# A change to a kernel

A Trainium2 kernel in Tile for eight cores. Each change is traced through the code before it is run; then its result is given, and at the end why.

## The inputs

From the reference program:

~~~python
D_MODEL = 1024
BATCH = 1
SEQ = 1024
DEPTH = 1
DEC_BATCH = 1
DEC_SEQ = 1024
PAST_LEN = 128
HEAD_DIM = 64
A_HEADS = 8
A_KV = 2
B_HEADS = 8
B_KV = 2
A_WIDTH = A_HEADS * HEAD_DIM
B_WIDTH = B_HEADS * HEAD_DIM
WINDOW = 128
BLOCK = 128
N_META = 16
GRID_W = 64
ROPE_THETA = 10000.0
LN_EPS = 1e-5
RMS_EPS = 1e-6
NEG_INF = -1e30
ALPHA = (2.0 * DEPTH) ** 0.25
BETA = (8.0 * DEPTH) ** -0.25
IN_SPLITS = (A_HEADS * HEAD_DIM, A_KV * HEAD_DIM, A_KV * HEAD_DIM, A_WIDTH,
             B_HEADS * HEAD_DIM, B_KV * HEAD_DIM, B_KV * HEAD_DIM, B_WIDTH,
             D_MODEL, D_MODEL)
D_IN = sum(IN_SPLITS)
kernel_name = "hybrid_window_axial_gqa_encoder"
_drawn_inputs = setup_float32
def setup_float32(seed: int = 0) -> dict:
    key = jax.random.key(0)
    ks = jax.random.split(key, 13)
    f32 = jnp.float32
    return {
        "x_prompt": jax.random.normal(ks[0], (BATCH, SEQ, D_MODEL), f32),
        "x_sample": jax.random.normal(ks[1], (DEC_BATCH, DEC_SEQ, D_MODEL), f32),
        "meta_tokens": jax.random.normal(ks[2], (N_META, D_MODEL), f32),
        "w_in": jax.random.normal(ks[3], (DEPTH, D_MODEL, D_IN), f32) * D_MODEL ** -0.5,
        "attn_a_sink": jax.random.normal(ks[4], (DEPTH, A_HEADS), f32) * 0.5,
        "q_norm_b": 1.0 + 0.02 * jax.random.normal(ks[5], (DEPTH, HEAD_DIM), f32),
        "k_norm_b": 1.0 + 0.02 * jax.random.normal(ks[6], (DEPTH, HEAD_DIM), f32),
        "w_branch_a": jax.random.normal(ks[7], (DEPTH, A_WIDTH, D_MODEL), f32) * (A_WIDTH ** -0.5 * BETA),
        "w_branch_b": jax.random.normal(ks[8], (DEPTH, B_WIDTH, D_MODEL), f32) * (B_WIDTH ** -0.5 * BETA),
        "w_out": jax.random.normal(ks[9], (DEPTH, D_MODEL, D_MODEL), f32) * (D_MODEL ** -0.5 * BETA),
        "ln_gain": 1.0 + 0.02 * jax.random.normal(ks[10], (DEPTH, D_MODEL), f32),
        "ln_bias": 0.02 * jax.random.normal(ks[11], (DEPTH, D_MODEL), f32),
    }
def setup_float32(seed=0):
    import zlib
    import numpy as np
    out = dict(_drawn_inputs(seed))
    spreads = {}
    factors = {'meta_tokens': 8.0,
     'w_in': 4.794,
     'attn_a_sink': 8.0,
     'q_norm_b': 8.0,
     'k_norm_b': 8.0,
     'w_branch_a': 5.43,
     'w_branch_b': 8.0,
     'w_out': 4.8,
     'ln_gain': 2.919,
     'ln_bias': 2.83}
    for name, (base, spread) in spreads.items():
        noise = np.random.default_rng([zlib.crc32(name.encode()), seed]).standard_normal(out[name].shape)
        drawn = base * np.exp(spread * noise) if base else spread * noise
        out[name] = __import__('jax').numpy.asarray(drawn.astype(out[name].dtype))
    for name, factor in factors.items():
        out[name] = (out[name] * factor).astype(out[name].dtype)
    return out
def setup_inputs():
    return {k: jnp.asarray(v).astype(jnp.bfloat16) for k, v in setup_float32(0).items()}
~~~

## The kernel

This version passes the check below. Parts that the changes do not touch are left out, as marked.

~~~python
import math
import numpy as np
import concourse.bass as bass
from concourse import mybir
F32 = mybir.dt.float32
F16 = mybir.dt.float16
BF = mybir.dt.bfloat16
OP = mybir.AluOpType
AF = mybir.ActivationFunctionType
AX = mybir.AxisListType
MESH = ("core_a", "core_b", "hbm")
NEG = -1.0e30
ALPHA = 2.0 ** 0.25
def input_shard_spec():
    return {
        "x_prompt": (None, MESH, None),
        "x_sample": (None, MESH, None),
    }
def _rope_tables():
# ... lines 20 to 25 left out
    tab_a = np.concatenate([ca, ca, -sa, sa], axis=1)
# ... lines 27 to 30 left out
    inv_b = theta ** (-np.arange(0, 32, 2, dtype=np.float64) / 32)
    ar, ac = row[:, None] * inv_b[None, :], col[:, None] * inv_b[None, :]
    cb = np.concatenate([np.cos(ar), np.cos(ar), np.cos(ac), np.cos(ac)], axis=1)
    sb = np.concatenate([-np.sin(ar), np.sin(ar), -np.sin(ac), np.sin(ac)], axis=1)
    return np.concatenate([tab_a, cb, sb], axis=1).astype(np.float16)
def _band_masks():
    q = np.arange(128)[:, None]
    k = np.arange(128)[None, :]
    left = np.where(k >= q, 0.0, NEG)
    right = np.where(k <= q, 0.0, NEG)
    out = np.zeros((8, 128, 400), np.float32)
    for r in range(8):
        out[r, :, 0:128] = left if r > 0 else NEG
        out[r, :, 256:384] = right if r < 7 else NEG
    return out.reshape(8 * 128, 400)
def kernel(tc, ins, outs):
    nc = tc.nc
    pe, dve, act, pool, sp = nc.tensor, nc.vector, nc.scalar, nc.gpsimd, nc.sync
    groups = [list(range(8))]
    rope = _rope_tables()
    t_real = nc.inline_tensor(np.ascontiguousarray(rope[16:]), name="rope_real")
    t_meta = nc.inline_tensor(np.ascontiguousarray(rope[:16]), name="rope_meta")
    t_mask = nc.inline_tensor(_band_masks(), name="band_mask")
    t_eye = nc.inline_tensor(np.eye(128, dtype=np.float32), name="eye")
    w_in = ins["w_in"][0].rearrange("(k p) n -> p k n", p=128)
    w_ba = ins["w_branch_a"][0].rearrange("(k p) n -> p k n", p=128)
    w_bb = ins["w_branch_b"][0].rearrange("(k p) n -> p k n", p=128)
    w_o = ins["w_out"][0].rearrange("(k p) n -> p k n", p=128)
    C_KB, C_VB, C_KA, C_VA, C_ALL = 0, 128, 258, 386, 514
# ... lines 60 to 105 stand in the diff
        recv = [cp.tile([128, 8, C_ALL], F16, name=f"recv{s}") for s in range(2)]
# ... lines 107 to 127 stand in the diff
                for s in range(2):
# ... lines 129 to 138 stand in the diff
            t2 = wp.tile([P, H * 64], F16, name=f"rt2_{tag}")
            t2v = t2[:].rearrange("p (h s e) -> p h s e", h=H, s=2)
            c = tab[0:P, 0:64].unsqueeze(1).to_broadcast([P, H, 64])
            dve.tensor_tensor(o, src.rearrange("p (h d) -> p h d", h=H), c, OP.mult)
            for s in range(2):
                sn = tab[0:P, 64 + s * 32:96 + s * 32].unsqueeze(1).to_broadcast([P, H, 32])
                dve.tensor_tensor(t2v[:, :, s, :], i[:, :, 1 - s, :], sn, OP.mult)
            return t2
        def rope_b(out, src, tab, P, H, tag):
            i = src.rearrange("p (h c s e) -> p h c s e", h=H, c=2, s=2)
            t2 = wp.tile([P, H * 64], F16, name=f"rt2_{tag}")
            t2v = t2[:].rearrange("p (h c s e) -> p h c s e", h=H, c=2, s=2)
            c = tab[0:P, 0:64].unsqueeze(1).to_broadcast([P, H, 64])
            dve.tensor_tensor(out.rearrange("p (h d) -> p h d", h=H), src.rearrange("p (h d) -> p h d", h=H), c, OP.mult)
            sv = tab[0:P, 64:128].rearrange("p (c s e) -> p c s e", c=2, s=2)
            for s in range(2):
                sn = sv[:, :, s, :].unsqueeze(1).to_broadcast([P, H, 2, 16])
# ... lines 156 to 168 stand in the diff
        mT = cp.tile([128, 8, 16], BF, name="mT")
        def do_xt(s):
            t = ps_w("xt_ps", BF, 1024)
            for k in range(8):
                pe.transpose(t[:, k * 128:(k + 1) * 128], x[s][:, k * 128:(k + 1) * 128], eyeb[:])
            v = t[:].rearrange("p (k q) -> p k q", k=8)
            dve.tensor_copy(xT[:, 0:4, s * 128:(s + 1) * 128], v[:, 0:4, :])
            act.copy(xT[:, 4:8, s * 128:(s + 1) * 128], v[:, 4:8, :])
        def do_mt():
            tm = ps_w("xt_ps", BF, 1024)
# ... lines 179 to 189 stand in the diff
            act.copy(raw[:], ps.rearrange("p (a b) -> p a b", a=2)[:, :, 0:128])
            kb = wp.tile([P, 128], F16, name=f"kb_{rt_tag}")
            t2 = rope_b(kb[:], raw[:, 1, :], tabs[1], P, 2, f"k{rt_tag}")
            dve.tensor_tensor(kb[:], kb[:], t2[:], OP.add)
            ka = wp.tile([P, 128], F16, name=f"ka_{rt_tag}")
            t2 = rope_a(ka[:], raw[:, 0, :], tabs[0], P, 2, f"k{rt_tag}")
            dve.tensor_tensor(ka[:], ka[:], t2[:], OP.add)
            dve.tensor_tensor(kb[:].rearrange("p (h d) -> p h d", h=2), kb[:].rearrange("p (h d) -> p h d", h=2),
# ... lines 198 to 204 stand in the diff
            act.copy(pack[s][:, C_VA:C_VA + 128], ps[:, 128:256])
            return ka, kb
        def kv_send(s, ka, kb):
            tp = ps_w("kt_ps", F16, 256)
# ... lines 209 to 220 stand in the diff
                r = slice(g * 64, (g + 1) * 64)
                pool.tensor_copy(kaug[s][g][r, 0:1024].rearrange("p (b k) -> p b k", b=8), recv[s][r, :, C_KB:C_KB + 128])
            for i in range(3):
                pool.tensor_copy(band[s][:, i:i + 1, :], recv[s][:, bass.ds((pid + (7 + i)) % 8, 1), C_KA:C_ALL])
        kmT = cp.tile([128, 2, 16], F16, name="kmT")
        bd = cp.tile([64, 2, 4, 64], F16, name="bd")
        def kv_meta():
            ps = ps_w("kv_ps")
            for k in range(8):
                pe.matmul(ps[0:16, :], lhsT=mT[:, k, :], rhs=wkv[:, k, :], start=(k == 0), stop=(k == 7))
            ka, kb = kv_post(ps[0:16, :], 16, (tabm_a, tabm_k), "m")
            act.copy(vm[:, :, :, 0:64], ps[0:16, :].rearrange("p (a b) -> p a b", a=2)[:, :, 128:256]
                     .rearrange("p a (g d) -> p a g d", g=2))
            return ka, kb
        def meta_finish(ka, kb):
            tp = ps_w("kt_ps", F16, 256)
            pe.transpose(tp[:, 0:16], ka[:], eyeh[0:16, 0:16])
            pe.transpose(tp[:, 16:32], kb[:], eyeh[0:16, 0:16])
            dve.tensor_copy(kmT[:], tp[:, 0:32].rearrange("p (a b) -> p a b", a=2))
            for s in range(2):
                for g in range(2):
                    pool.tensor_copy(kaug[s][g][g * 64:(g + 1) * 64, 1024:1040], kmT[g * 64:(g + 1) * 64, 1, :])
            rep = cp.tile([16, 4, 16], F16, name="rep")
            dve.tensor_copy(rep[:], eyeh[0:16, 0:16].unsqueeze(1).to_broadcast([16, 4, 16]))
            bdm = cp.tile([64, 4], F32, name="bdm")
            dve.tensor_reduce(bdm[:], eye[0:64, 0:64].rearrange("p (j m) -> p j m", j=4), axis=AX.X, op=OP.add)
            ps = ps_w("bd_ps")
            for g in range(2):
                pe.matmul(ps[0:64, g * 64:(g + 1) * 64], lhsT=rep[:].rearrange("p j m -> p (j m)"),
                          rhs=vm[:, 0, g, 0:64], start=(g == 0), stop=True, skip_group_check=True)
# ... lines 251 to 258 stand in the diff
            qr = wp.tile([128, 512], F16, name="qr")
            qp = wp.tile([128, 512], F16, name="qp", bufs=3)
            hd = qr[:].rearrange("p (g j d) -> p g j d", g=2, j=4)
            od = qp[:].rearrange("p (j g d) -> p g j d", g=2, j=4)
            if br == 0:
                t2 = rope_a(qr[:], raw[:], tab_a, 128, 8, "q")
                dve.tensor_tensor(qr[:], qr[:], t2[:], OP.add)
                dve.tensor_scalar(od, hd, 0.125, None, OP.mult)
            else:
# ... lines 268 to 275 stand in the diff
            if br == 0:
                act.copy(qTa[s][:].rearrange("p j q -> p (j q)"), tp[:])
            else:
                act.copy(qaug[s][0][0:64, :], tp[0:64, :])
                dve.tensor_copy(qaug[s][1][64:128, :], tp[64:128, :])
        u = [[cp.tile([128, 512], F16, name=f"u{br}{s}") for s in range(2)] for br in range(2)]
        def do_z(br, s):
            ps = ps_w("z_ps")
            w = (wza, wzb)[br]
            for k in range(8):
                pe.matmul(ps[:], lhsT=xT[:, k, s * 128:(s + 1) * 128], rhs=w[:, k, :], start=(k == 0), stop=(k == 7))
                if k == 3:
                    yield
            th = wp.tile([128, 512], BF, name="zth")
            act.activation(th[:], ps[:], AF.Tanh, scale=0.5)
            dve.scalar_tensor_tensor(u[br][s][:], th[:], 1.0, ps[:], OP.add, OP.mult)
            yield
        tg = cp.tile([128, 16, 256], BF, name="tg")
        wg = []
        def do_gates(c):
            ps = ps_w("g_ps")
            for i in range(2):
                w = wg[(c + i) // 4]
                for k in range(8):
                    pe.matmul(ps[:, i * 256:(i + 1) * 256], lhsT=w[:, k, ((c + i) % 4) * 128:((c + i) % 4 + 1) * 128],
                              rhs=xT[:, k, :], start=(k == 0), stop=(k == 7), skip_group_check=True)
                if i == 0:
                    yield
            act.activation(tg[:, c:c + 2, :].rearrange("p c q -> p (c q)"), ps[:], AF.Tanh, scale=0.5)
            yield
        flip = [0]
        def evac(out, in_):
            flip[0] += 1
            if flip[0] % 2:
                dve.tensor_copy(out, in_)
            else:
                act.copy(out, in_)
        yT = [[cp.tile([128, 4, 128], BF, name=f"yT{br}{s}") for s in range(2)] for br in range(2)]
        def y_tr(br, s, y):
            tp = ps_w("yt_ps", BF, 512)
            for c in range(4):
# ... lines 317 to 323 stand in the diff
            sm = wp.tile([128, 8], F32, name="sma")
            first = [True]
            def scores(j):
                Ss = [ps_w("Sa") for g in range(2)]
                for g in range(2):
                    pe.matmul(Ss[g][:, 0:384], lhsT=qTa[s][g * 64:(g + 1) * 64, j, :], rhs=band[s][g * 64:(g + 1) * 64, :, 0:128],
                              start=True, stop=True, skip_group_check=True)
                for g in range(2):
                    pe.matmul(Ss[g][:, 384:400], lhsT=qTa[s][g * 64:(g + 1) * 64, j, :], rhs=kmT[g * 64:(g + 1) * 64, 0, :],
                              start=False, stop=True, skip_group_check=True)
                for g in range(2):
                    h = g * 4 + j
                    dve.tensor_tensor_reduce(out=Ss[g][:, 0:400], in0=Ss[g][:, 0:400], in1=mask[:], scale=-1.0,
                                             scalar=nsink[:, h:h + 1], op0=OP.add, op1=OP.min, accum_out=nm[:, h:h + 1])
                    act.activation(P[:, j, :, g], Ss[g][:, 0:400], AF.Exp, bias=nm[:, h:h + 1], scale=-1.0,
                                   accum_out=sm[:, h:h + 1])
            def trans(j):
                tp = ps_w("pt_ps")
                for b in range(3):
                    pe.transpose(tp[:, b * 128:(b + 1) * 128], P32[:, j, b * 128:(b + 1) * 128], eye[:])
                pt = wp.tile([128, 3, 128, 2], F16, name="pta")
                evac(pt[:].rearrange("p b q g -> p (b q g)").bitcast(F32), tp[:, 0:384])
                return pt
            def pv(j, pt):
                for g in range(2):
                    h = g * 4 + j
                    for b in range(3):
                        pe.matmul(O[:, h * 64:(h + 1) * 64], lhsT=pt[:, b, :, g],
# ... lines 352 to 355 left out
            yield
            scores(1)
            yield
            pts = {}
            for j in range(4):
                pts[j] = trans(j)
                yield
                if j + 2 < 4:
                    scores(j + 2)
                    yield
                if j >= 1:
                    pv(j - 1, pts[j - 1])
                    yield
# ... lines 369 to 371 left out
            dve.tensor_tensor(es[:], nm[:], sinkf[:], OP.add)
            act.activation(es[:], es[:], AF.Exp)
            dve.tensor_tensor(sm[:], sm[:], es[:], OP.add)
# ... lines 375 to 377 left out
            yield
            tp = ps_w("mt_ps", F32, 128)
            pe.transpose(tp[0:64, :], pm[:], eye[:])
            mt = wp.tile([64, 128, 2], F16, name="mt")
            evac(mt[:].bitcast(F32).rearrange("p a b -> p (a b)"), tp[0:64, :])
            yield
            for g in range(2):
                pe.matmul(O[:, g * 256:(g + 1) * 256], lhsT=mt[:, :, g],
                          rhs=bd[:, g, :, :].rearrange("p j d -> p (j d)"),
                          start=False, stop=True, skip_group_check=True)
            y = wp.tile([128, 512], BF, name="y")
            t = wp.tile([128, 512], F16, name="yt")
            dve.tensor_tensor(t[:].rearrange("p (h d) -> p h d", h=8), O[:].rearrange("p (h d) -> p h d", h=8),
                              rc[:].unsqueeze(2).to_broadcast([128, 8, 64]), OP.mult)
            dve.tensor_tensor(y[:], t[:], u[0][s][:], OP.mult)
            yield
            yield
            y_tr(0, s, y)
            yield
        def b_max(s):
            mx = wp.tile([128, 8, 3], F32, name="mxb")
            mss = [ps_w("ms_ps", F32, 64) for g in range(2)]
            for j in range(4):
                for g in range(2):
                    pe.matmul(mss[g][:, j * 16:(j + 1) * 16], lhsT=qaug[s][g][g * 64:(g + 1) * 64, j * 128:(j + 1) * 128],
                              rhs=kmT[g * 64:(g + 1) * 64, 1, :], start=(j == 0), stop=True, skip_group_check=True)
            for g in range(2):
                dve.tensor_reduce(mx[:, g * 4:(g + 1) * 4, 2:3].rearrange("p j o -> p (j o)"),
                                  mss[g][:].rearrange("p (j m) -> p j m", j=4), axis=AX.X, op=OP.max)
            yield
            for j in range(4):
                for half in range(2):
                    Ss = [ps_w("Sb") for g in range(2)]
                    for g in range(2):
                        pe.matmul(Ss[g][:], lhsT=qaug[s][g][g * 64:(g + 1) * 64, j * 128:(j + 1) * 128],
                                  rhs=recv[s][g * 64:(g + 1) * 64, half * 4:(half + 1) * 4, C_KB:C_KB + 128],
                                  start=True, stop=True)
                    for g in range(2):
                        h = g * 4 + j
                        dve.tensor_reduce(mx[:, h, half:half + 1], Ss[g][:], axis=AX.X, op=OP.max)
                    yield
            nv = nmx[s][:].rearrange("p (j c) -> p j c", j=4)
            for g in range(2):
                dve.tensor_reduce(nv[:, :, 64 - 64 * g], mx[:, g * 4:(g + 1) * 4, :], axis=AX.X, op=OP.max, negate=True)
            yield
            ps = ps_w("nm_ps")
            for j in range(4):
                pe.matmul(ps[0:68, j * 128:(j + 1) * 128], lhsT=nmx[s][:, j * 68:(j + 1) * 68], rhs=eyeh[:],
                          start=(j == 0), stop=True, skip_group_check=True)
            dve.tensor_copy(qaug[s][0][64:68, :], ps[64:68, :])
# ... lines 428 to 434 stand in the diff
                for j in range(4):
                    rhs = vm[:, 1, g, :] if b == 8 else recv[s][:, b, C_VB + g * 65:C_VB + (g + 1) * 65]
                    pe.matmul(O[g][:, j * 65:(j + 1) * 65], lhsT=pt[0:n, j * 128:(j + 1) * 128], rhs=rhs,
                              start=(b == 8 and j == 0), stop=True, skip_group_check=True)
            y = wp.tile([128, 512], BF, name="y")
            t = wp.tile([128, 512], F16, name="yt")
            def fin(g):
                v = O[g][:, 0:260].rearrange("p (j c) -> p j c", j=4)
                rc = wp.tile([128, 4], F32, name="rcb")
                dve.reciprocal(rc[:], v[:, :, 64])
                c = slice(g * 256, (g + 1) * 256)
                dve.tensor_tensor(t[:, c].rearrange("p (h d) -> p h d", h=4), v[:, :, 0:64],
                                  rc[:].unsqueeze(2).to_broadcast([128, 4, 64]), OP.mult)
                dve.tensor_tensor(y[:, c], t[:, c], u[1][s][:, c], OP.mult)
# ... lines 449 to 454 stand in the diff
                pt = wp.tile([128, 512], F16, name="ptb", bufs=6)
                act.activation(pt[0:n, :], ps[0:n, :], AF.Exp)
                todo.append((g, b, pt))
                if len(todo) > 3:
                    g_, b_, p_ = todo.pop(0)
                    pv(g_, b_, p_)
                    if b_ == 7:
                        fin(g_)
                yield
            for g_, b_, p_ in todo:
                pv(g_, b_, p_)
                yield
            fin(1)
            yield
            yield
            y_tr(1, s, y)
            yield
        def tail(s):
            mg = wp.tile([128, 8, 128], BF, name="mg")
            for c in range(0, 8, 4):
                us = []
                for br, w in ((0, wba), (1, wbb)):
                    ps = ps_w("u_ps")
                    for i in range(4):
                        for k in range(4):
                            pe.matmul(ps[:, i * 128:(i + 1) * 128], lhsT=w[:, k, (c + i) * 128:(c + i + 1) * 128],
                                      rhs=yT[br][s][:, k, :], start=(k == 0), stop=(k == 3), skip_group_check=True)
                    m = wp.tile([128, 4, 128], BF, name=f"m{br}")
                    dve.scalar_tensor_tensor(m[:], tg[:, br * 8 + c:br * 8 + c + 4, s * 128:(s + 1) * 128], 1.0,
                                             ps[:].rearrange("p (c q) -> p c q", c=4), OP.add, OP.mult)
                    us.append(m)
                    yield
                dve.tensor_tensor(mg[:, c:c + 4, :], us[0][:], us[1][:], OP.add)
            v = wp.tile([128, 1024], F32, name="v", bufs=1)
            st = wp.tile([128, 2, 6], F32, name="st")
            for n in range(2):
                ps = ps_w("o_ps")
                for k in range(8):
                    pe.matmul(ps[:], lhsT=mg[:, k, :], rhs=wo[n][:, k, :], start=(k == 0), stop=(k == 7))
                    if k == 3:
                        yield
                dve.scalar_tensor_tensor(v[:, n * 512:(n + 1) * 512], x[s][:, n * 512:(n + 1) * 512], 4.0 * ALPHA, ps[:], OP.mult, OP.add)
                dve.bn_stats(st[:, n, :], v[:, n * 512:(n + 1) * 512])
                yield
            mv = wp.tile([128, 2], F32, name="mv")
            dve.bn_aggr(mv[:], st[:].rearrange("p a b -> p (a b)"))
            ve = wp.tile([128, 1], F32, name="ve")
            dve.tensor_scalar(ve[:], mv[:, 1:2], 16.0e-5, None, OP.add)
            rs = wp.tile([128, 1], F32, name="lrs")
            pool.tensor_tensor(rs[:], ve[:], mhalf[:, 0:1], OP.pow)
            o = wp.tile([128, 2, 512], BF, name="o", bufs=1)
            og = [cp.tile([128, 8, 512], BF, name=f"og{s}{n}", tag="wt", bufs=9) for n in range(2)]
            with tc.collective(replica_groups=groups, shared_outs=[og[0][:], og[1][:]], sems=2) as cc:
                for n in range(2):
                    c = slice(n * 512, (n + 1) * 512)
                    dve.scalar_tensor_tensor(v[:, c], v[:, c], mv[:, 0:1], lng[:, 0, c], OP.subtract, OP.mult)
                    dve.scalar_tensor_tensor(o[:, n, :], v[:, c], rs[:, 0:1], lng[:, 1, c], OP.mult, OP.add)
                    inc = cc.remote_dma_broadcast_einops(og[n][:], o[:, n, :], remote_sem=cc.sems[n], repeat="R p c -> S p R c")
                    cc.wait_inc(cc.sems[n], inc, acquire=[og[n][:]])
# ... lines 514 to 587 stand in the diff
~~~

## The check

Each version is built for the chip and then run in the instruction-level simulator with its race detector on. The run must end, and the outputs must be finite and agree with the reference within bounds. A version can fail by a data race, a semaphore race, a deadlock, NaN or inf, wrong values, a read of memory that it has not written, or a refusal by the build. The simulator fills memory that was never written with NaN and refuses most reads of bytes that still belong to an earlier tile. Tile gives a tile its slot at its first write; tiles of one tag take their slots in the order in which the code first writes them, while other ready work may be reordered; a deadlock over slots is found when the kernel is built.

## Change 1, to the kernel above

~~~diff
--- before.py
+++ after.py
@@ -60,46 +60,45 @@
     with tc.sbuf_pool(name="const", bufs=1) as cp, \
             tc.sbuf_pool(name="work", bufs=2) as wp, \
             tc.psum_pool(name="ps", bufs=1) as pp:
+        E = mybir.EngineType
+        order = tc.manual_schedule(engines={E.PE, E.Pool, E.SP, E.DVE, E.Activation})
+        order.__enter__()
+        SYNC = mybir.DependencyInfo(mybir.DependencyClass.Sync, mybir.DependencyReason.DATA)
+        warm = cp.tile([128, 512], BF, name="warm")
+        dve.memset(warm[:], 0.0)
         x = [cp.tile([128, 1024], BF, name=f"x{s}") for s in range(2)]
-        sp.dma_start(out=x[0][:], in_=ins["x_prompt"][0])
         eye = cp.tile([128, 128], F32, name="eye_sb")
         act.dma_start(out=eye[:], in_=t_eye[:, :])
-        pid_a = act.partition_id()
+        sp.dma_start(out=x[0][:], in_=ins["x_prompt"][0])
         pid = pool.partition_id()
+        act.dma_start(out=x[1][:], in_=ins["x_sample"][0])
         wkv = cp.tile([128, 8, 512], BF, name="wkv", tag="wt", bufs=9)
         for i in range(2):
-            sp.dma_start(out=wkv[:, i * 4:(i + 1) * 4, 0:256], in_=w_in[:, i * 4:(i + 1) * 4, 512:768])
-            sp.dma_start(out=wkv[:, i * 4:(i + 1) * 4, 256:512], in_=w_in[:, i * 4:(i + 1) * 4, 1792:2048])
-            if i == 0:
-                act.dma_start(out=x[1][:], in_=ins["x_sample"][0])
+            for c, n0 in ((0, 512), (256, 1792)):
+                sp.dma_start(out=wkv[:, i * 4:(i + 1) * 4, c:c + 256], in_=w_in[:, i * 4:(i + 1) * 4, n0:n0 + 256])
         rt = cp.tile([128, 256], F16, name="rt")
-        act.dma_start(out=rt[:], in_=t_real[bass.ds(pid_a * 128, 128), :])
+        pool.dma_start(out=rt[:], in_=t_real[bass.ds(pid * 128, 128), :])
         gains = cp.tile([128, 2, 64], BF, name="gains")
+        act.dma_start(out=gains[:, 1, :], in_=ins["k_norm_b"][0].partition_broadcast(128))
         act.dma_start(out=gains[:, 0, :], in_=ins["q_norm_b"][0].partition_broadcast(128))
-        act.dma_start(out=gains[:, 1, :], in_=ins["k_norm_b"][0].partition_broadcast(128))
         xm = cp.tile([16, 1024], BF, name="xm")
         act.dma_start(out=xm[:], in_=ins["meta_tokens"][:, :])
         rtm = cp.tile([16, 256], F16, name="rtm")
-        act.dma_start(out=rtm[:], in_=t_meta[:, :])
+        pool.dma_start(out=rtm[:], in_=t_meta[:, :])
         def wtile(name, src, k, n, after=None):
             t = cp.tile([128, k, n], BF, name=name, tag="wt", bufs=9)
             d = sp.dma_start(out=t[:], in_=src)
             if after is not None:
                 tc.add_manual_dep(d.ins, after.ins.name, SYNC, reason="weights behind the exchange")
             return t
-        SYNC = mybir.DependencyInfo(mybir.DependencyClass.Sync, mybir.DependencyReason.DATA)
         wqb = wtile("wqb", w_in[:, :, 1280:1792], 8, 512)
         wqa = wtile("wqa", w_in[:, :, 0:512], 8, 512)
         sink = cp.tile([128, 8], BF, name="sink")
-        act.dma_start(out=sink[:], in_=ins["attn_a_sink"][0].partition_broadcast(128))
+        sp.dma_start(out=sink[:], in_=ins["attn_a_sink"][0].partition_broadcast(128))
         mask = cp.tile([128, 400], F32, name="mask")
-        act.dma_start(out=mask[:], in_=t_mask[bass.ds(pid_a * 128, 128), :])
-        wzb = wtile("wzb", w_in[:, :, 2048:2560], 8, 512)
-        wza = wtile("wza", w_in[:, :, 768:1280], 8, 512)
+        pool.dma_start(out=mask[:], in_=t_mask[bass.ds(pid * 128, 128), :])
         eyeb = cp.tile([128, 128], BF, name="eyeb")
-        dve.tensor_copy(eyeb[:], eye[:])
         eyeh = cp.tile([128, 128], F16, name="eyeh")
-        dve.tensor_copy(eyeh[:], eye[:])
         mhalf = cp.tile([128, 8], F32, name="mhalf")
         dve.memset(mhalf[:], -0.5)
         pack = [cp.tile([128, C_ALL], F16, name=f"pack{s}") for s in range(2)]
@@ -107,21 +106,23 @@
         kaug = [[cp.tile([128, 1040], F16, name=f"kaug{s}{g}") for g in range(2)] for s in range(2)]
         qaug = [[cp.tile([128, 512], F16, name=f"qaug{s}{g}") for g in range(2)] for s in range(2)]
         nmx = [cp.tile([128, 276], F16, name=f"nmx{s}") for s in range(2)]
-        for s in range(2):
-            for g in range(2):
-                pool.memset(pack[s][:, C_VB + g * 65 + 64:C_VB + g * 65 + 65], 1.0)
-            pool.memset(kaug[s][0][64:68, :], 1.0)
-            pool.memset(kaug[s][1][0:64, :], 0.0)
-            pool.memset(kaug[s][1][0:4, :], 1.0)
-            pool.memset(qaug[s][1][0:64, :], 0.0)
-            pool.memset(nmx[s][:], 0.0)
         vm = cp.tile([16, 2, 2, 65], F16, name="vm")
-        pool.memset(vm[:], 1.0)
+        scr = cp.tile([128, 1], F32, name="scr")
+        def set_constants():
+            for s in range(2):
+                for g in range(2):
+                    dve.memset(pack[s][:, C_VB + g * 65 + 64:C_VB + g * 65 + 65], 1.0)
+                dve.memset(kaug[s][0][64:68, :], 1.0)
+                dve.memset(kaug[s][1][0:64, :], 0.0)
+                dve.memset(kaug[s][1][0:4, :], 1.0)
+                dve.memset(qaug[s][1][0:64, :], 0.0)
+                dve.memset(nmx[s][:], 0.0)
+            dve.memset(vm[:], 1.0)
         def swap_b(ap):
             return ap.rearrange("p (c s e) -> p c s e", c=2, s=2)
-        def make_tables(src, P, name):
+        def make_tables(src, P, name, which=(1, 0)):
             out = [src[0:P, 0:128]]
-            for g in range(2):
+            for g in which:
                 tb = cp.tile([P, 128], F16, name=f"tb{g}_{name}")
                 pool.tensor_tensor(tb[:, 0:64], src[0:P, 128:192], gains[0:P, g, :], OP.mult)
                 gs, ss, ds_ = (swap_b(a) for a in (gains[0:P, g, :], src[0:P, 192:256], tb[:, 64:128]))
@@ -129,10 +130,8 @@
                     pool.tensor_tensor(ds_[:, :, s, :], ss[:, :, s, :], gs[:, :, 1 - s, :], OP.mult)
                 out.append(tb)
             return out
-        tab_a, tab_q, tab_k = make_tables(rt, 128, "r")
-        tabm_a, _, tabm_k = make_tables(rtm, 16, "m")
         def ps_w(name, dt=F32, n=512):
-            return pp.tile([128, n], dt, name=name, tag="w", bufs=6)
+            return pp.tile([128, n], dt, name=name, tag="w", bufs=5)
         def rope_a(out, src, tab, P, H, tag):
             o = out.rearrange("p (h d) -> p h d", h=H)
             i = src.rearrange("p (h s e) -> p h s e", h=H, s=2)
@@ -156,13 +155,13 @@
                 dve.tensor_tensor(t2v[:, :, :, s, :], i[:, :, :, 1 - s, :], sn, OP.mult)
             return t2
         def rstd_of(ps, P, H, extra_scale, tag):
+            f = 1.0 / (64.0 * extra_scale * extra_scale)
             sq = wp.tile([P, H * 64], BF, name=f"sq_{tag}")
-            act.activation(sq[:], ps, AF.Square)
+            act.activation(sq[:], ps, AF.Square, scale=f ** 0.5)
             ss = wp.tile([P, H], F32, name=f"ss_{tag}")
             dve.tensor_reduce(ss[:], sq[:].rearrange("p (h d) -> p h d", h=H), axis=AX.X, op=OP.add)
-            f = 1.0 / (64.0 * extra_scale * extra_scale)
-            dve.tensor_scalar(ss[:], ss[:], f, 1e-6 * 64.0 * f, OP.mult, OP.add)
             rs = wp.tile([P, H], F32, name=f"rs_{tag}")
+            dve.tensor_scalar(ss[:], ss[:], 1e-6 * 64.0 * f, None, OP.add)
             pool.tensor_tensor(rs[:], ss[:], mhalf[0:P, 0:H], OP.pow)
             return rs
         xT = cp.tile([128, 8, 256], BF, name="xT")
@@ -179,11 +178,9 @@
             for k in range(8):
                 pe.transpose(tm[:, k * 16:(k + 1) * 16], xm[:, k * 128:(k + 1) * 128], eyeb[0:16, 0:16])
             dve.tensor_copy(mT[:], tm[:, 0:128].rearrange("p (k q) -> p k q", k=8))
-        def proj(s, w, name):
-            ps = ps_w(name)
-            for k in range(8):
+        def proj(ps, s, w, ks=range(8)):
+            for k in ks:
                 pe.matmul(ps[:], lhsT=xT[:, k, s * 128:(s + 1) * 128], rhs=w[:, k, :], start=(k == 0), stop=(k == 7))
-            return ps
         def kv_post(ps, P, tabs, rt_tag):
             rs = rstd_of(ps[:, 256:384], P, 2, 1.0, f"k{rt_tag}")
             raw = wp.tile([P, 2, 128], F16, name=f"kraw_{rt_tag}")
@@ -198,7 +195,8 @@
                               rs[:].unsqueeze(2).to_broadcast([P, 2, 64]), OP.mult)
             return ka, kb
         def kv_real(s):
-            ps = proj(s, wkv, "kv_ps")
+            ps = ps_w("kv_ps")
+            proj(ps, s, wkv)
             ka, kb = kv_post(ps[:], 128, (tab_a, tab_k), "r")
             act.copy(pack[s][:, C_VB:C_VB + 130].rearrange("p (g d) -> p g d", g=2)[:, :, 0:64],
                      ps[:, 384:512].rearrange("p (g d) -> p g d", g=2))
@@ -209,12 +207,12 @@
             pe.transpose(tp[:, 0:128], kb[:], eyeh[:])
             pe.transpose(tp[:, 128:256], ka[:], eyeh[:])
             dve.tensor_copy(pack[s][:, C_KB:C_KB + 128], tp[:, 0:128])
-            last = dve.tensor_copy(pack[s][:, C_KA:C_KA + 128], tp[:, 128:256])
+            dve.tensor_copy(pack[s][:, C_KA:C_KA + 128], tp[:, 128:256])
             with tc.collective(replica_groups=groups, shared_outs=[recv[s][:]], sems=1) as cc:
                 (r_,) = cc.sems
                 inc = cc.remote_dma_broadcast_einops(recv[s][:], pack[s][:], remote_sem=r_, repeat="R p c -> S p R c")
                 cc.wait_inc(r_, inc, acquire=[recv[s][:]])
-            return last
+            return pool.memset(scr[:], 0.0)
         band = [cp.tile([128, 3, 256], F16, name=f"band{s}") for s in range(2)]
         def unpack(s):
             for g in range(2):
@@ -251,8 +249,11 @@
             for j in range(4):
                 dve.tensor_scalar(bd[:, :, j, :], ps[0:64, 0:128].rearrange("p (g d) -> p g d", g=2), bdm[:, j:j + 1], None, OP.mult)
         qTa = [cp.tile([128, 4, 128], F16, name=f"qTa{s}") for s in range(2)]
-        def q_proj(br, s):
-            ps = proj(s, (wqa, wqb)[br], "q_ps")
+        def q_proj(br, s, out):
+            ps = ps_w("q_ps")
+            proj(ps, s, (wqa, wqb)[br], range(0, 4))
+            yield
+            proj(ps, s, (wqa, wqb)[br], range(4, 8))
             rs = rstd_of(ps[:], 128, 8, 0.125, "q") if br else None
             raw = wp.tile([128, 512], F16, name="qraw")
             act.copy(raw[:], ps[:])
@@ -268,8 +269,10 @@
                 t2 = rope_b(qr[:], raw[:], tab_q, 128, 8, "q")
                 dve.tensor_tensor(qr[:], qr[:], t2[:], OP.add)
                 dve.tensor_tensor(od, hd, rs[:].rearrange("p (g j) -> p g j", g=2).unsqueeze(3).to_broadcast([128, 2, 4, 64]), OP.mult)
-            return qp
-        def q_tr(br, s, qp):
+            out[br, s] = qp
+            yield
+        def q_tr(br, s):
+            qp = qps[br, s]
             tp = ps_w("qt_ps", F16, 512)
             for j in range(4):
                 pe.transpose(tp[:, j * 128:(j + 1) * 128], qp[:, j * 128:(j + 1) * 128], eyeh[:])
@@ -317,7 +320,7 @@
                 pe.transpose(tp[:, c * 128:(c + 1) * 128], y[:, c * 128:(c + 1) * 128], eyeb[:])
             evac(yT[br][s][:].rearrange("p c q -> p (c q)"), tp[:])
         def attn_a(s):
-            O = pp.tile([128, 512], F32, name="O", tag="O", bufs=2)
+            O = pp.tile([128, 512], F32, name="O", tag="O", bufs=3)
             P = wp.tile([128, 4, 400, 2], F16, name="Pa", bufs=1)
             P32 = P[:].rearrange("p j c g -> p (j c g)").bitcast(F32).rearrange("p (j c) -> p j c", j=4)
             nm = wp.tile([128, 8], F32, name="nma")
@@ -428,7 +431,7 @@
             act.copy(qaug[s][1][0:4, :], ps[0:4, :])
             yield
         def b_pv(s):
-            O = [pp.tile([128, 512], F32, name="O", tag="O", bufs=2) for g in range(2)]
+            O = [pp.tile([128, 512], F32, name="O", tag="O", bufs=3)]
             todo = []
             def pv(g, b, pt):
                 n = 16 if b == 8 else 128
@@ -449,6 +452,8 @@
             units = [(g, b) for g in range(2) for b in (8, 0, 1, 2, 3, 4, 5, 6, 7)]
             for i, (g, b) in enumerate(units):
                 n = 16 if b == 8 else 128
+                if i == 9:
+                    O.append(pp.tile([128, 512], F32, name="O", tag="O", bufs=3))
                 r = slice(0, 68) if g == 0 else slice(0, 128)
                 ps = ps_w("St")
                 pe.matmul(ps[0:n, :], lhsT=kaug[s][g][r, b * 128:b * 128 + n], rhs=qaug[s][g][r, :], start=True, stop=True)
@@ -514,74 +519,76 @@
             for n in range(2):
                 sp.dma_start(out=outs[s][0].rearrange("(r p) c -> p r c", r=8)[:, :, n * 512:(n + 1) * 512], in_=og[n][:])
             yield
-        E = mybir.EngineType
-        fill = []
-        def filler(n=1):
-            while n > 0 and fill:
+        def mix(*parts):
+            live = [[0, n, g] for g, n in parts]
+            while live:
+                p = min(live, key=lambda e: e[0] / e[1])
+                p[0] += 1
                 try:
-                    next(fill[0])
-                    n -= 1
+                    next(p[2])
                 except StopIteration:
-                    fill.pop(0)
-        def run(gen, per=1, every=1):
-            for i, _ in enumerate(gen):
-                if i % every == 0:
-                    filler(per)
-        def drain():
-            while fill:
-                filler()
-        with tc.manual_schedule(engines={E.PE, E.Pool, E.SP}):
-            do_xt(0)
-            k0 = kv_real(0)
-            do_xt(1)
-            k1 = kv_real(1)
-            qb0 = q_proj(1, 0)
-            kv_send(0, *k0)
-            qa0 = q_proj(0, 0)
-            last = kv_send(1, *k1)
-            for i in range(4):
-                wg.append(wtile(f"wg{i}", w_in[:, :, 2560 + i * 512:2560 + (i + 1) * 512], 8, 512, last))
-            wba = wtile("wba", w_ba, 4, 1024, last)
-            wbb = wtile("wbb", w_bb, 4, 1024, last)
-            wo = [wtile(f"wo{i}", w_o[:, :, i * 512:(i + 1) * 512], 8, 512, last) for i in range(2)]
-            lng = cp.tile([128, 2, 1024], BF, name="lng")
-            sp.dma_start(out=lng[:, 0, :], in_=ins["ln_gain"][0].partition_broadcast(128))
-            sp.dma_start(out=lng[:, 1, :], in_=ins["ln_bias"][0].partition_broadcast(128))
-            nsink = cp.tile([128, 8], F32, name="nsink")
-            dve.tensor_scalar(nsink[:], sink[:], -1.0, None, OP.mult)
-            sinkf = cp.tile([128, 8], F32, name="sinkf")
-            dve.tensor_copy(sinkf[:], sink[:])
-            q_tr(1, 0, qb0)
-            do_mt()
-            km = kv_meta()
-            qb1 = q_proj(1, 1)
-            q_tr(0, 0, qa0)
-            meta_finish(*km)
-            qa1 = q_proj(0, 1)
-            q_tr(1, 1, qb1)
-            unpack(0)
-            fill.extend([do_z(1, 0), do_z(0, 0), do_z(1, 1), do_z(0, 1)])
-            filler(2)
-            q_tr(0, 1, qa1)
-            fill.extend([do_gates(c) for c in range(0, 16, 2)])
-            run(b_max(0), 2)
-            unpack(1)
-            def zip_run(a, b, per, fper):
-                done = [False, False]
-                gens = [a, b]
-                while not all(done):
-                    for k in range(2):
-                        for _ in range(per[k]):
-                            if not done[k]:
-                                try:
-                                    next(gens[k])
-                                except StopIteration:
-                                    done[k] = True
-                    filler(fper)
-            zip_run(b_pv(0), attn_a(0), (2, 1), 0)
-            fill.append(tail(0))
-            run(b_max(1), 2)
-            zip_run(b_pv(1), attn_a(1), (2, 1), 1)
-            drain()
-            for _ in tail(1):
+                    live.remove(p)
+        def seq(*gens):
+            for g in gens:
+                yield from g
+        def done(*gens):
+            for _ in seq(*gens):
                 pass
+        qps = {}
+        dps = ps_w("warm_ps")
+        for i in range(7):
+            pe.matmul(dps[:], lhsT=warm[:, 0:128], rhs=warm[:], start=True, stop=True)
+        eyeb = cp.tile([128, 128], BF, name="eyeb")
+        dve.tensor_copy(eyeb[:], eye[:])
+        dve.tensor_copy(eyeh[:], eye[:])
+        do_xt(0)
+        do_xt(1)
+        tab_a, tab_k, tab_q = make_tables(rt, 128, "r")
+        set_constants()
+        k0 = kv_real(0)
+        k1 = kv_real(1)
+        qb0 = q_proj(1, 0, qps)
+        next(qb0)
+        kv_send(0, *k0)
+        done(qb0)
+        qb1 = q_proj(1, 1, qps)
+        next(qb1)
+        sent = kv_send(1, *k1)
+        wzb = wtile("wzb", w_in[:, :, 2048:2560], 8, 512, sent)
+        wza = wtile("wza", w_in[:, :, 768:1280], 8, 512, sent)
+        for i in range(4):
+            wg.append(wtile(f"wg{i}", w_in[:, :, 2560 + i * 512:2560 + (i + 1) * 512], 8, 512, sent))
+        wba = wtile("wba", w_ba, 4, 1024, sent)
+        wbb = wtile("wbb", w_bb, 4, 1024, sent)
+        wo = [wtile(f"wo{i}", w_o[:, :, i * 512:(i + 1) * 512], 8, 512, sent) for i in range(2)]
+        lng = cp.tile([128, 2, 1024], BF, name="lng")
+        sp.dma_start(out=lng[:, 0, :], in_=ins["ln_gain"][0].partition_broadcast(128))
+        sp.dma_start(out=lng[:, 1, :], in_=ins["ln_bias"][0].partition_broadcast(128))
+        tabm_a, tabm_k = make_tables(rtm, 16, "m", (1,))
+        done(qb1)
+        q_tr(1, 0)
+        do_mt()
+        qa0 = q_proj(0, 0, qps)
+        next(qa0)
+        km = kv_meta()
+        done(qa0)
+        q_tr(1, 1)
+        qa1 = q_proj(0, 1, qps)
+        next(qa1)
+        meta_finish(*km)
+        nsink = cp.tile([128, 8], F32, name="nsink")
+        dve.tensor_scalar(nsink[:], sink[:], -1.0, None, OP.mult)
+        sinkf = cp.tile([128, 8], F32, name="sinkf")
+        dve.tensor_copy(sinkf[:], sink[:])
+        done(qa1)
+        unpack(0)
+        q_tr(0, 0)
+        gates = [do_gates(c) for c in range(0, 16, 2)]
+        mix((b_max(0), 11), (seq(do_z(1, 0), do_z(0, 0), do_z(1, 1), do_z(0, 1)), 8))
+        q_tr(0, 1)
+        unpack(1)
+        mix((b_pv(0), 24), (b_max(1), 11), (seq(*gates[0:1]), 2))
+        mix((b_pv(1), 24), (attn_a(0), 16), (seq(*gates[1:3]), 4))
+        mix((attn_a(1), 16), (seq(*gates[3:8]), 10), (tail(0), 9))
+        done(tail(1))
+        order.__exit__(None, None, None)
~~~

### Trace

1. Hunks in order.
 - Setup: `manual_schedule` now opens at the top and adds DVE and Activation. `warm` is new. The DMAs for rt, rtm, mask and sink change queues. `wzb`/`wza` move later. The first `eyeb` tile loses its write, and `eyeh` is written later.
 - Constants: Pool memsets become DVE memsets in `set_constants`. `scr` is new. `make_tables` takes `which`.
 - PSUM: tag "w" goes from 6 to 5 slots, tag "O" from 2 to 3.
 - `rstd_of`: the factor moves into the Square scale.
 - `proj`/`q_proj`: split into generators; results go to `qps`.
 - `kv_send`: returns a Pool memset of `scr`.
 - `b_pv`: the second O tile is created at i == 9.
 - Driver: `filler` and `zip_run` become `mix`, `seq` and `done`; the gates and tail(0) share the last mix.

2. Names first. `eyeb` is bound twice. `do_xt` and `y_tr` look it up when called, and both are called after the second binding and its `dve.tensor_copy(eyeb[:], eye[:])`. The first tile is never written or read, so it takes no slot. `SYNC` is now bound before `wtile`. `which=(1, 0)` returns [src, tb1, tb0], which matches `tab_a, tab_k, tab_q`; `(1,)` matches `tabm_a, tabm_k`. The names agree.

3. Are the constants written before their readers? `set_constants()` precedes `kv_real(0)`, so the ones columns of pack are in place before the sends, `vm` before `kv_meta` overwrites its 64 columns, and `nmx`, `qaug` and `kaug` before `q_tr`, `unpack` and `b_max`. `mhalf` is set by DVE before any Pool pow. Closed by the position of that call.

4. `rstd_of`: (sqrt(f)·x)² summed gives f·Σx², and then 1e-6·64·f is added. For k, f = 1/64 and eps is 1e-6. For q, extra_scale 0.125 gives f = 1. The arithmetic is unchanged.

5. PSUM total: 5 + 3 = 8 banks of 2 KiB, exactly the eight per partition that the Trainium skill gives for PSUM. Can slots of "w" lock up under fixed order? Tiles held across a yield: one in `q_proj`, one in `do_z` or `do_gates`, one `o_ps` in tail. `scores` and `b_max` take two and consume them in the same step. The worst mix is the last: 2 (Sa) + 1 (g_ps) + 1 (o_ps) = 4 of 5. In the mix with b_max(1): St 1 + Sb 2 + gate 1 = 4. No cycle appears.

6. "O": b_pv(0) uses two. In the next mix, b_pv(1) uses two and attn_a(0) one, so three. attn_a(1) starts only after that mix has emptied. With i == 9, `pv` for g = 1 runs when `todo` exceeds 3, hence after the append. `fin(0)` follows when the popped unit is (0, 7). Fits.

7. Tag "wt", nine slots: wkv, wqb, wqa, wzb, wza, wg0 to wg3 fill them. wba then needs wqb freed (last read in `qb1`), wbb needs wkv (`kv_meta`), wo0 needs wqa (`qa1`), wo1 needs wzb (`do_z`). SP stalls on these in order, but none of those readers needs a later SP load: sink was issued earlier, and lng is read only in tail. og00 and og01 follow wza and wg0, whose readers, `do_z` and gates c = 0, 2, are emitted before. No deadlock is seen.

8. `qp` has bufs=3 and four tiles: qb0, qb1, qa0, qa1. The fourth write comes in `done(qa1)`, and `q_tr(1, 0)`, the last read of the first, stands before it. Each `qps[br, s]` key is set by a `done` before its `q_tr`. Good.

9. `sent` is a Pool memset emitted after the exchange instructions, and the weight DMAs get a Sync edge to it. The second `kv_send` rewrites `scr` on the same engine. Nobody reads `scr`, so its value carries nothing.

10. Now the mixes. `mix` picks the smallest steps/weight, the first on ties. `gates[k]` covers c = 2k: `act.activation(tg[:, c:c + 2, :]...)` runs in its second step (first yield after i = 0, second after the activation). The mix with b_pv(0) runs gates[0:1]: tg 0, 1. The next runs gates[1:3]: tg 2 to 5. So when the last mix starts, tg 6 to 15 have not been written by anything.

11. What does tail read? `tg[:, br * 8 + c:br * 8 + c + 4, s * 128:(s + 1) * 128]`. Its first step (c = 0, br = 0) reads tg 0:4. The second (br = 1) reads tg 8:12. The third reads 4:8 and the fourth 12:16. Are gates 8 to 11 emitted before the second tail step?

12. Run `mix((attn_a(1), 16), (seq(*gates[3:8]), 10), (tail(0), 9))` by hand.
 - All at 0: A steps to 0.0625, G to 0.1 (gates[3], first half), T to 0.111 (reads tg 0:4, written).
 - A, at 0.0625, is least: to 0.125.
 - G, at 0.1, is least: to 0.2 (gates[3] activates tg 6:8).
 - T, at 0.111, is least, against A 0.125 and G 0.2: tail takes its second step.
 That step emits `dve.scalar_tensor_tensor(m[:], tg[:, 8:12, 0:128], 1.0, ...)`. Only gates c = 0, 2, 4, 6 have been emitted; gates[4] (c = 8) starts at G's third step and gates[5] (c = 10) at its fifth.

13. Can scheduling rescue this? Dependencies come from access history in traced order, so this read has no writer to wait for. The later activation into tg 8:10 becomes a write after that read and waits for it. DVE and Activation are also held to written order. The deferral therefore cannot swap them. Could the bytes be valid anyway? `tg` is one tile under its own tag in a bufs=1 pool, and only `do_gates` writes it; no memset touches it. The read takes never-written bytes, on every schedule.

14. Middle and last trips: the third step reads 4:8, written by gates[2] and gates[3]. For the fourth, T is at 3/9 = 0.333 while G reaches 0.4 just before, that is four steps, tg up to 9; 12:16 is again unwritten. tail(1) runs after all gates and reads valid data.

15. Consequence downstream: m for br = 1 goes into `mg`, then `wo`, `bn_stats` and the s = 0 output, so the NaN fill would spread through outs[0] if the read itself were not stopped. The race detector has no unordered pair here, since the later write is ordered after the read.

16. Weighing: slots, names and constants close, and no build fault shows. The certain fault is tail(0)'s second step reading tg 8:12 before gates[4] and gates[5] write it. That read of unwritten memory comes ahead of the NaN it would produce, so the forecast is a failure by an uninitialised read, with NaN as the next likeliest label.

Verdict before the run: it reads memory that it has not written, or goes out of bounds (chance of passing: 4 in 100).

### Result

The version read memory that it had not written, or went out of bounds.

~~~text
concourse.bass_interp.WorkerFailure: Worker process crashed during simulation: 1 (exit code 1), 2 (exit code 1), 3 (exit code 1), 4 (exit code 1), 5 (exit code 1), 6 (exit code 1), 7 (exit code 1), 8 (exit code 1)
Worker 1 raised RuntimeError: Attempt to read data for sbuf tensor tg_169 (id: 49) accessed memory that's uninitialized
(The other workers' errors are in this exception's `raised`, and on stderr.)
~~~

## Trying a fix

Step 12 of the trace found this: `tail(0)`'s second step reads `tg[:, 8:12, 0:128]` before `gates[4]` and `gates[5]` write it. The message's `tg_169` is that `tg` tile, and workers 1 to 8 all stop. Step 14's read of 12:16 is mended too.

~~~diff
--- before.py
+++ after.py
@@ -590,5 +590,5 @@
         mix((b_pv(0), 24), (b_max(1), 11), (seq(*gates[0:1]), 2))
         mix((b_pv(1), 24), (attn_a(0), 16), (seq(*gates[1:3]), 4))
-        mix((attn_a(1), 16), (seq(*gates[3:8]), 10), (tail(0), 9))
+        mix((attn_a(1), 16), (seq(*gates[3:8], tail(0)), 19))
         done(tail(1))
         order.__exit__(None, None, None)
~~~

`seq` exhausts `gates[3:8]` before `tail(0)` starts, so all 16 columns of `tg` are written before any tail reads them, and `attn_a(1)` still interleaves. The PSUM demand on tag "w" falls to two score tiles plus one gate or tail tile, of 5. The `og` tiles now follow every reader of the gate weights. What remains is a fault that the early stop hid, in the output exchange or the final values; none is visible. Chance of passing: 88 in 100.

The patched version passed the check.

The run confirms that with `seq(*gates[3:8], tail(0))` the outputs agree with the reference within the check's bounds, and no slot deadlock or race appears; it was not run on a chip. This cures the fault: `tg` 6 to 15 are written before any tail reads them, and the reads themselves stay. It gives up the interleaving of `tail(0)` with the gates, though tail's first three steps need fewer gates; `attn_a(1)` still overlaps both. `tail(1)` needed no mending.

## Why change 1 failed

The rule comes from the code and the message: a read's dependency reaches back only to writes already emitted.

In the first kernel the same reads were protected because `fill.append(tail(0))` queued tail behind all the gates, and `filler` exhausts `fill[0]` first.

On a chip the code would multiply leftover SBUF bytes into the s = 0 output, so this is harm (not run).

The trace in hindsight. The forecast was right, and by the real cause. Step 12 decided it, with step 10's count of written `tg` columns; step 14's second unwritten read, 12:16, holds by the same hand count.

The run settles that the build found no slot deadlock, so steps 5 to 8 hold that far. The NaN spread of step 15 is not run. Steps 5 and 6 lean on `attn_a`, part of whose body is left out; step 12 does not, since A takes only two steps before tail's second.

To carry over. When a change interleaves generators by weight, run the selection by hand and check, for each read of a shared tile, that the generator which writes those columns has already emitted the write. A read emitted before its writer gets no wait for it.
